# A change to a kernel

A Trainium2 kernel in raw Bass. Each change is traced through the code before it is run; then its result is given, and at the end why.

## The inputs

From the reference program:

~~~python
D_MODEL = 2048
BATCH = 1
SEQ = 256
DEPTH = 2
CHUNK = 64
N_A_LAYERS = DEPTH // 2
N_B_LAYERS = DEPTH - N_A_LAYERS
HG_KDIM = 128
HG_HEADS = D_MODEL // HG_KDIM
HG_VDIM = D_MODEL // HG_HEADS
HG_FDIM = HG_HEADS * HG_KDIM
HG_BLOCK = CHUNK // 4
FOX_HDIM = 128
FOX_HEADS = D_MODEL // FOX_HDIM
Q_BLOCK = 128
FORGET_BIAS_INIT = 2.0
EPS = 1e-6
DEPTH_2 = 1
RNN_WIDTH = D_MODEL
RNN_BLOCKS = 16
CONV_WIDTH = 4
RG_C = 8.0
N_HEADS = 16
HEAD_DIM = D_MODEL // N_HEADS
KV_RANK = 512
IDX_HEADS = 16
IDX_DIM = 64
TOPK_MAX = 256
PEER_HEADS = 8
PEER_KEYS = 128
PEER_EXPERTS = PEER_KEYS * PEER_KEYS
PEER_QDIM = 256
PEER_TOPK = 16
PEER_CHUNK = 128
SPLITS = (RNN_WIDTH, N_HEADS * HEAD_DIM, KV_RANK, IDX_HEADS * IDX_DIM, IDX_DIM, IDX_HEADS, D_MODEL, D_MODEL)
IN_WIDTH = sum(SPLITS)
_drawn_inputs = setup_inputs
def setup_inputs(seed=0):
    out = dict(first_inputs(seed))
    for name, value in second_inputs(seed + 1).items():
        if name != "x":
            out[name + "_2"] = value
    return out
def setup_inputs(seed=0):
    import zlib
    import numpy as np
    out = dict(_drawn_inputs(seed))
    spreads = {}
    factors = {'k_norm_w': 3.372,
     'b_q_norm_w': 3.721,
     'b_out_norm_w': 2.962,
     'rg_ba_2': 19.397,
     'rg_bx_2': 11.483,
     'kv_norm_g_2': 4.129,
     'idx_ln_g_2': 3.333,
     'idx_ln_b_2': 5.631,
     'conv_b_2': 3.027,
     'norm_ffn_g_2': 3.403}
    for name, (base, spread) in spreads.items():
        noise = np.random.default_rng([zlib.crc32(name.encode()), seed]).standard_normal(out[name].shape)
        drawn = base * np.exp(spread * noise) if base else spread * noise
        out[name] = __import__('jax').numpy.asarray(drawn.astype(out[name].dtype))
    for name, factor in factors.items():
        out[name] = (out[name] * factor).astype(out[name].dtype)
    return out
~~~

## The kernel

This version passes the check below. Parts that the changes do not touch are left out, as marked.

~~~python
from contextlib import ExitStack
import concourse.bass as bass
from concourse import mybir
ALU = mybir.AluOpType
ACT = mybir.ActivationFunctionType
AX = mybir.AxisListType
F32 = mybir.dt.float32
F32R = mybir.dt.float32r
F16 = mybir.dt.float16
U32 = mybir.dt.uint32
ds = bass.ds
P = 128
D = 2048
T = 256
KC = D // P
NT = T // P
HEADS = 16
PAIRS = HEADS // 2
G = 2 * P
W2 = 2 * T
EPS = 1e-6
HD_SCALE = float(P) ** -0.5
# ... lines 23 to 27 left out
KV_RANK = 512
RC = KV_RANK // P
IDX_HEADS = 16
IDX_DIM = 64
TOPK = min(256, T // 4)
RG_C = 8.0
FG_ROWS = 3 * HEADS
PEER_HEADS = 8
PEER_TOPK = 16
PEER_EXPERTS = P * P
SLOTS_PER_TOKEN = PEER_HEADS * PEER_TOPK
BJ = 32
BLOCKS = P // BJ
# ... lines 41 to 51 stand in the diff
    "U3": [n for n in range(TURNS + 1) if n % 2 == 1 or n >= TURNS],
    "V2": [20, 22, 24, 26, 28, 29, 30, 31],
    "V3": [n for n in range(27) if n % 8 != 7],
}
ROW_AT = {}
# ... lines 57 to 62 stand in the diff
LOWER_ROWS_SUM_AT = 2
G_SCALE = 2.0 ** 14
FH = KC // 2
PRM = {}
for _n in ("a_norm", "a_lb", "a_onorm", "kv_norm", "b_norm", "b_onorm", "mix", "cw0", "cw1", "cw2", "cw3",
           "cb", "ba", "bx", "lam", "ffn", "fin"):
# ... lines 69 to 74 left out
NPRM = PRM["idx_b"] + 1
# ... lines 76 to 78 left out
_n = 0
for _k, _v in UNITS.items():
# ... lines 81 to 89 left out
PAIRED = BLOCKS - 2
SUM_BANKS = {0: (6, 2, 3, 7, 4, 5, 0, 1), 1: (6, 4, 5, 7, 0, 1, 2, 3), 3: (2, 3, 6, 7, 4, 5, 0, 1)}
# ... lines 92 to 103 left out
def program(nc, x_fm, prm_h, f_bias_h, w_in_a, w_out_a, w_fgate, w_kv, w_in_b, w_out_b, w_latent, w_ikey, w_iquery, w_in_c,
            rg_wa, rg_wx, w_uk, w_uv, w_out_c, w_q, keys1, keys2, peer_u, peer_v, peer_u_rows, out):
    ctx = ExitStack()
    with ctx:
        def sb_in(stack, name, shape, dt=F32):
            return stack.enter_context(nc.sbuf_tensor(name, shape, dt))
        def sem(name):
            return ctx.enter_context(nc.semaphore(name))
        def sb(name, shape, dt=F32):
            return sb_in(ctx, name, shape, dt)
        xT = sb("xT", [P, KC, T])
# ... lines 115 to 119 left out
        eps = sb("eps", [P, 1])
        qw = sb("qw", [P, 1])
        m = ExitStack()
        raw = sb_in(m, "raw", [P, RAW, KC * P])
# ... lines 124 to 150 stand in the diff
        vf = sq[:, 1, :].rearrange("p (j t) -> p j t", j=2)
        kw_fm = sq[:, 1, 0:T]
        sp = sb_in(layers, "sp", [P, 8, KC])
        B = [ctx.enter_context(nc.psum_tensor(f"bank{b}", [P, 512], F32)) for b in range(8)]
        w_loaded = [sem(f"w_loaded{s}") for s in range(RAW)]
        hi_ready = sem("hi_ready")
        lo_ready = sem("lo_ready")
        mm_done = sem("mm_done")
        sp_passed = sem("sp_passed")
        params_in = sem("params_in")
        first_half_in = sem("first_half_in")
        x_in = [sem(f"x_in{c}") for c in range(4)]
# ... lines 163 to 175 left out
        ul_ready = sem("ul_ready")
        hf_ready = sem("hf_ready")
        hh_ready = sem("hh_ready")
        hl_ready = sem("hl_ready")
        mixed = sem("mixed")
        oh_ready = sem("oh_ready")
        ol_ready = sem("ol_ready")
        def per_stage(stage, names):
            return {n: sem(f"{stage}_{n}") for n in names.split()}
        sA = per_stage("A", "z_scaled fz_read qz_ready vf_ready vt_done v_ready sig_ready gate_read f_ready lv_done at_ready o_done o_read "
                            "osq_ready oss_done ors_ready")
# ... lines 187 to 201 stand in the diff
        q_a = sb_in(m, "q_a", [P, W2])
        QL = [sb_in(m, f"QL{n}", [P, W2]) for n in range(LEVELS + 1)]
        KL = [sb_in(m, f"KL{n}", [P, W2]) for n in range(LEVELS + 1)]
        TL = [sb_in(m, f"TL{n}", [P, W2 >> n]) for n in range(LEVELS)]
# ... lines 206 to 288 left out
        crs = sb_in(x, "crs", [P, T])
# ... lines 290 to 292 left out
        kst = sb_in(x, "kst", [P, 4, NT])
        kiT = sb_in(x, "kiT", [P, T])
        qi = sb_in(x, "qi", [P, 2, W2])
        relu = sb_in(x, "relu", [P, 4, SC])
        epsv_c = sb_in(x, "epsv_c", [P, T])
# ... lines 298 to 338 left out
        tops = sb_in(r, "tops", [P, NT, PEER_HEADS, PEER_TOPK])
        place = sb_in(r, "place", [P, NT, 2, SLOTS_PER_TOKEN])
# ... lines 341 to 370 stand in the diff
        x.close()
        rows = [sb_in(m, f"rows{n}", [P, D // 2]) for n in range(2)]
        x = ExitStack()
        ident_r = sb_in(x, "ident_r", [P, P], F32R)
# ... lines 375 to 382 stand in the diff
        def col(name, j):
            return prm[:, ds(j + PRM[name], 1)] if not isinstance(j, int) else prm[:, PRM[name] + j:PRM[name] + j + 1]
# ... lines 385 to 412 left out
        def _(eng):
# ... lines 414 to 467 left out
            for n, k_ in enumerate((keys1, keys2)):
                eng.dma_start(keys[:, n, :], k_).then_inc(sQ["keys_in"], 16)
            row("Q", w_q, KC)
            def block_of(name, table, b):
                with eng.Fori(0, BJ // PER_PAIR) as i:
# ... lines 473 to 478 stand in the diff
                eng.dma_start(out[:, 4 * g:4 * g + 4, :], xT[:, 4 * g:4 * g + 4, :]).then_inc(sQ["stored"], 16)
            eng.wait_ge(sQ["stored"], 16 * 4)
        @block.gpsimd
        def _(eng):
# ... lines 483 to 515 left out
                last = eng.memset(KL[n][:, :], 0.0)
            last.then_inc(consts_ready, 1)
# ... lines 518 to 524 stand in the diff
                eng.tensor_tensor(z, z_parts[:, n % 2, 0:DENSE], z_parts[:, n % 2, DENSE:2 * DENSE], ALU.add).then_inc(sQ["z_step"], 1)
            def fetch_row(n):
                if n >= 4 * ROWS:
                    return
                if n >= 2:
# ... lines 530 to 545 stand in the diff
                    if (name, b, n) == ("U", 1, 1):
                        eng.wait_ge(sQ["slots_step"], 4)
# ... lines 548 to 552 left out
        def _(eng):
# ... lines 554 to 672 left out
            def a_levels(i):
# ... lines 674 to 681 left out
                for l in range(LEVELS):
                    h = 1 << l
                    bank, at = (B[5 + l // 2], (l % 2) * T) if l < 6 else (B[3], 0)
# ... lines 685 to 795 left out
            s = sX
            u = BASE["X"]
            first_unscaled("C", u, latent_bank(0))
# ... lines 799 to 812 stand in the diff
                    n = 4 * g + q
                    if past_zero(n - 3):
                        eng.wait_ge(sX["relu_ready"], n - 3)
                    pr = slice(IDX_DIM * (q % 2), IDX_DIM * (q % 2 + 1))
# ... lines 817 to 820 left out
                    last.then_inc(sX["rel_done"], 1)
            for g in range(4):
                bank = 3 if g % 2 == 0 else 2
                if past_zero(g - 1):
                    eng.wait_ge(s["qi_ready"], g - 1)
# ... lines 826 to 837 stand in the diff
            eng.wait_ge(sX["ckv_ready"], 1)
            def last_index_scores():
# ... lines 840 to 941 left out
            def spread(b, i, c):
                n = i * PER_PAIR + (b * TURNS + c)
                eng.wait_ge(s["pairs_ready"], n + 1)
                if past_zero(n - 1):
                    eng.wait_ge(s["gated"], n - 1)
# ... lines 947 to 949 left out
                last.then_inc(s["g_done"], 1)
            def turn_tokens(c):
                if c == 0:
                    eng.wait_ge(hl_ready, SPLIT_AT["Q"] + FH)
                if past_zero(c - 1):
# ... lines 955 to 966 stand in the diff
                last.then_inc(s["row_sums_step"], 1)
            def dots(b, i, c):
                n = i * PER_PAIR + (b * BJ + c)
                if past_zero(n - 1):
                    eng.wait_ge(s["z_step"], (n - 1) * 2)
# ... lines 972 to 1010 left out
            def value_products(bank, k, c, j, n, opens, closes):
                for e in range(2):
                    w_h, w_l = wh[k % RAW][:, j * FH + 2 * n + e, :], low_rows(k, j * FH + 2 * n + e)
                    out_ = bank[:, e * T:e * T + DENSE]
# ... lines 1015 to 1028 left out
            def v_block(b):
# ... lines 1030 to 1042 left out
                def half(f):
                    q = 2 * b + f
                    ends = b == BLOCKS - 1 and f == 1
# ... lines 1046 to 1133 left out
        def _(eng):
            def rsqrt(out, src, scale, bias=eps):
                if bias is None:
                    eng.activation(out, src, ACT.Ln, scale=scale)
                else:
                    eng.activation(out, src, ACT.Ln, bias=bias[0:out.shape[0], 0:1], scale=scale)
                eng.drain()
                return eng.activation(out, out, ACT.Exp, scale=-0.5)
# ... lines 1142 to 1314 left out
            def softmax_exp(s, i, prob, nmax, rsum):
                eng.wait_ge(s["nmax_ready"], i + 1)
                for j in range(2):
                    for t in range(NT):
                        p = prob[:, j, t * P:t * P + (t + 1) * P]
                        last = eng.activation(p, p, ACT.Exp, bias=nmax[:, 2 * j + t:2 * j + t + 1],
                                              accum_out=rsum[:, 2 * j + t:2 * j + t + 1])
# ... lines 1322 to 1386 left out
            u = BASE["X"]
            for n in range(2):
                eng.wait_ge(mm_done, 2 * (u + 2 + n + 1))
                for c in (n, n + 2):
# ... lines 1391 to 1411 stand in the diff
                for q in range(4):
                    n = 4 * g + q
                    eng.wait_ge(s["rel_done"], n + 1)
                    if past_zero(n - 3):
                        eng.wait_ge(s["relu_used"], n - 3)
                    eng.activation(relu[:, n % 4, :], B[4 + n % 4][:, 0:SC], ACT.Relu).then_inc(s["relu_ready"], 1)
            for g in range(4):
# ... lines 1419 to 1421 left out
                eng.activation(qi[:, g % 2, :], B[3 if g % 2 == 0 else 2][:, :], ACT.Copy,
                               scale=float(IDX_DIM) ** -0.5).then_inc(s["qi_ready"], 1)
# ... lines 1424 to 1427 left out
            def c_body(i, first, final=False):
# ... lines 1429 to 1448 left out
                eng.activation(qT_c[:, :, :].rearrange("p h t -> p (h t)"), B[1][:, :], ACT.Copy,
                               scale=HD_SCALE).then_inc(s["q_ready"], 1)
# ... lines 1451 to 1507 left out
            def keep_low_gates(b, i, c):
                n = i * PER_PAIR + (b * TURNS + c)
                eng.wait_ge(s["g_done"], n + 1)
                if past_zero(n - 1):
# ... lines 1512 to 1518 stand in the diff
                    last_turn = isinstance(i, int) and i > 0
                    if b >= 1 and not (last_turn and (c == PER_PAIR - 1 or i * PER_PAIR + c >= TURNS)):
                        keep_low_gates(b - 1, i, c)
                    if last_turn and c == PER_PAIR - 1 and b >= 1:
                        eng.wait_ge(s["gated"], b * TURNS)
                        act_high(b - 1, 0, 0)
                    eng.wait_ge(mm_done, unit(i, BASE[f"U{b}"] + c, 2, 2))
                    z = acts[b % 2][:, ds(i * PER_PAIR + c, 1), :].rearrange("p o t -> p (o t)")
                    eng.activation(z_parts[:, c % 2, :], B[DOT_BANK[b] + c % 2][:, 0:2 * DENSE], ACT.Copy).then_inc(s["z_step"], 1)
# ... lines 1528 to 1538 left out
            def act_high(b, f, c):
                eng.wait_ge(mm_done, unit(f * 2, BASE[f"V{b}"] + c, 2, -2))
                eng.activation(ah[c % 2][:, 0:2, :], acts[b % 2][:, 2 * c:2 * c + 2, :], ACT.Copy).then_inc(s["ah_ready"], 1)
            def final_squares(f, pairs_):
                for n in pairs_:
                    g = f * FH // 2 + n
                    eng.wait_ge(s["x_added"], ADDED[2 * BLOCKS - 2 + f] + (2 * n + 2 if f == 0 else max(2 * n + 2, FH - 3)))
                    eng.activation(xsq[:, g, :], chunk(xT, 2 * g, 2), ACT.Square).then_inc(s["xsq_ready"], 1)
                    if g < KC // 2 - 1:
                        eng.drain()
# ... lines 1549 to 1554 stand in the diff
                    if b == BLOCKS - 2 and n < TURNS:
# ... lines 1556 to 1562 stand in the diff
                        eng.wait_ge(s["gated"], BLOCKS * TURNS)
# ... lines 1564 to 1569 stand in the diff
                if name == "U":
                    gelus(b, 0)
                    with eng.Fori(1, BJ // PER_PAIR - 1) as i:
                        gelus(b, i)
                    gelus(b, BJ // PER_PAIR - 1)
                else:
# ... lines 1576 to 1579 left out
            eng.activation(rstd[:, :], B[SUM_BANKS[BLOCKS - 1][1]][:, 0:T], ACT.Sqrt, bias=eps[:, 0:1], scale=1.0 / D).then_inc(s["last_norm_step"], 1)
            for g in (1, 3):
                eng.wait_ge(s["y_ready"], g + 1)
                eng.dma_start(out[:, 4 * g:4 * g + 4, :], xT[:, 4 * g:4 * g + 4, :]).then_inc(s["stored"], 16)
        @block.vector
        def _(eng):
# ... lines 1586 to 1792 left out
            def a_masks(i, first, end):
# ... lines 1794 to 1801 left out
                for l in range(first, end):
                    h, nb = 1 << l, P >> (l + 1)
                    bank, at = (B[5 + l // 2], (l % 2) * T) if l < 6 else (B[3], 0)
# ... lines 1805 to 1957 left out
            stream_norm("C")
            s = sX
# ... lines 1960 to 1968 stand in the diff
            eng.tensor_scalar(kst[:, 3, :], kst[:, 0, :], -1.0 / IDX_DIM, None, ALU.mult)
            eng.drain()
# ... lines 1971 to 1994 stand in the diff
                for c in lows_at.get(n, ()):
                    low_part(0, u + c)
                eng.wait_ge(s["relu_ready"], n + 1)
# ... lines 1998 to 2002 left out
                last.then_inc(s["relu_used"], 1)
# ... lines 2004 to 2198 left out
            def gate(b, i, c, after=None):
# ... lines 2200 to 2207 left out
                eng.tensor_tensor(part, g_sum[c % 2][:, :, :], part, ALU.mult).then_inc(s["gated"], 1)
                if after is not None:
                    gate_rows(*after)
            def act_low(b, f, c):
                eng.wait_ge(s["ah_ready"], f * (BJ // 2) + (b * BJ + c + 1))
                eng.tensor_tensor(al[c % 2][:, :, :], acts[b % 2][:, 2 * c:2 * c + 2, :], ah[c % 2][:, 0:2, :].bitcast(F32),
                                  ALU.subtract).then_inc(s["al_ready"], 1)
# ... lines 2215 to 2227 stand in the diff
                for n, bits in enumerate((96, 30, 1)):
                    eng.tensor_scalar(row_bits[:, n, :], row_key2[:, :], bits, None, ALU.bitwise_and)
                eng.scalar_tensor_tensor(out=row_number[:, 0, :], in0=key1, scalar=2.0 * P, in1=row_number[:, 2, :], op0=ALU.mult, op1=ALU.add)
# ... lines 2231 to 2235 left out
                eng.scalar_tensor_tensor(out=row_parts[:, 1, :], in0=row_parts[:, 1, :], scalar=1.0 * P, in1=row_parts[:, 2, :], op0=ALU.mult, op1=ALU.add)
                eng.drain()
                eng.scalar_tensor_tensor(out=row_number[:, 2, :], in0=row_parts[:, 0, :], scalar=2.0 * P, in1=row_parts[:, 1, :], op0=ALU.mult, op1=ALU.add)
                eng.drain()
# ... lines 2240 to 2246 stand in the diff
                    return
                g = ROW_AT[stage, n]
                kind, r = g // ROWS, g % ROWS
                row = rows[g % 2]
                eng.wait_ge(row_in[g % 2], 16 * (g // 2 + 1))
                if kind < 2:
                    if r == 0:
                        eng.wait_ge(s["x_in"], 16 * GROUPS * (kind + 1))
                    last = eng.scalar_tensor_tensor(out=row[:, :], in0=row[:, :], scalar=1.0, in1=x_half[:, :], op0=ALU.mult, op1=ALU.mult,
                                                    accum_out=row_dot[:, kind, r:r + 1])
                elif r == 0:
                    last = eng.tensor_scalar(row_sum[:, :], row[:, :], row_act[:, 0:1], None, ALU.mult)
                else:
                    eng.drain()
                    last = eng.scalar_tensor_tensor(out=row_sum[:, :], in0=row[:, :], scalar=row_act[:, r:r + 1], in1=row_sum[:, :],
                                                    op0=ALU.mult, op1=ALU.add)
                last.then_inc(s["row_taken"], 1)
                if kind >= 2 and r == ROWS - 1:
# ... lines 2265 to 2278 stand in the diff
                for n in range(BJ):
                    u = BASE[f"U{b + 1}"] + n + 2
# ... lines 2281 to 2287 left out
            def add_experts(b, f, first=0, end=None):
                q = 2 * b + f
                if b == PAIRED:
                    for n in range(SUMS[q]):
                        bank_done(b, f, n)
                        x_ = xT[:, f * FH + 2 * n:f * FH + 2 * n + 2, 0:DENSE]
                        eng.tensor_tensor(x_, dense_sums(B[PAIR_BANKS[f][n]]), x_, ALU.add).then_inc(s["x_added"], 1)
                else:
                    for m in range(first, FH if end is None else end):
                        bank_done(b, f, m)
                        x_, bank = xT[:, f * FH + m, 0:DENSE], B[SUM_BANKS[b][m]]
                        eng.tensor_tensor(x_, bank[:, 0:DENSE], x_, ALU.add)
                        eng.drain()
                        eng.tensor_tensor(x_, bank[:, DENSE:2 * DENSE], x_, ALU.add).then_inc(s["x_added"], 1)
            def bank_done(b, f, n):
# ... lines 2303 to 2352 left out
            eng.wait_ge(s["slots_step"], 2)
# ... lines 2354 to 2358 left out
            scaled_pairs = scaled[:, :].rearrange("p (a two) -> p a two", two=2)
            eng.tensor_copy(gT[:, :, 0, :], scaled_pairs)
            eng.drain()
            eng.tensor_tensor(gT[:, :, 1, :], scaled_pairs, gT[:, :, 0, :], ALU.subtract)
            eng.drain().then_inc(s["slots_step"], 1)
            for c in range(2):
                hot_rows(0, 0, c)
                eng.drain()
                gate_rows(0, 0, c)
                eng.drain()
# ... lines 2369 to 2446 left out
~~~

## The check

Each version is built for the chip and then run in the instruction-level simulator with its race detector on. The run must end, and the outputs must be finite and agree with the reference within bounds. A version can fail by a data race, a semaphore race, a deadlock, NaN or inf, wrong values, a read of memory that it has not written, or a refusal by the build. The simulator fills memory that was never written with NaN and refuses most reads of bytes that still belong to an earlier tile.

## Change 1, to the kernel above

~~~diff
--- before.py
+++ after.py
@@ -41,11 +41,16 @@
 TG = T // BJ
 GROUPS = 4
 LAST = P // GROUPS
-DENSE = T - LAST
+MORE = 16
+MORE_GROUPS = P // MORE
+ROWED = LAST + MORE
+DENSE = T - ROWED
 TURNS = DENSE // TG
 ROWS = SLOTS_PER_TOKEN // GROUPS
+MORE_ROWS = SLOTS_PER_TOKEN // MORE_GROUPS
+ALL_ROWS = ROWS + MORE_ROWS
 ROW_TURNS = {
-    "U1": [n for n in range(3, BJ) if n % 2 == 1 or n >= TURNS],
+    "U1": [n for n in range(5, BJ) if n % 2 == 1 or n >= TURNS],
     "V0": [n for n in range(BJ) if n % 4 != 3 and n != 20 or n == 23],
     "U2": [n for n in range(BJ) if n % 2 == 1 or n >= TURNS - 2],
     "V1": [0, 1, 2, 4] + [n for n in range(9, BJ) if n % 4 != 3],
@@ -57,6 +62,21 @@
 for _k, _v in ROW_TURNS.items():
     for _n in _v:
         ROW_AT[_k, _n] = len(ROW_AT)
+assert len(ROW_AT) == 4 * ROWS
+MORE_TURNS = {
+    "V0": [n for n in range(BJ) if n % 8 in (0, 2, 3, 5, 6)],
+    "V1": [n for n in range(16) if n % 4 != 3] + [n for n in range(20, 30) if n != 24],
+    "V2": [n for n in range(13) if n % 2 == 0] + [n for n in range(20, BJ) if n % 2 == 0],
+    "V3": [n for n in range(23) if n % 5 in (0, 2)],
+}
+MORE_AT = {}
+for _k, _v in MORE_TURNS.items():
+    for _n in _v:
+        MORE_AT[_k, _n] = len(MORE_AT)
+assert len(MORE_AT) == 4 * MORE_ROWS
+MORE_GELU_AT = 17
+MORE_GATED_AT = 17
+MORE_IN_PLACE = range(MORE_AT["V2", 0], MORE_AT["V3", 0])
 X_ROWS_AT = 9
 ROWS_DOTTED_AT = 5
 ROWS_GATED_AT = 8
@@ -124,27 +144,23 @@
         m.close()
         wl = sb("wl", [P, RAW, KC * P], F32R)
         wh = [sb(f"wh{n}", [P, KC, P], F32R) for n in range(RAW)]
-        iota = sb("iota", [P, P])
-        prm = sb("prm", [P, NPRM])
-        sb("prm_offset", [P, 16])
-        fbias = sb("fbias", [FG_ROWS, 1])
-        ident = sb("ident", [P, P])
+        lb = sb("lb", [P, KC])
+        omlb = sb("omlb", [P, KC])
+        rg_c = sb("rg_c", [P, KC])
         ones = sb("ones", [P, P])
         ones_r = sb("ones_r", [P, P], F32R)
         pacer = ones[:, :].bitcast(F16)
-        lb = sb("lb", [P, KC])
-        omlb = sb("omlb", [P, KC])
-        rg_c = sb("rg_c", [P, KC])
         spare = sb("spare", [P, 16])
+        sb("prm_offset", [P, 16])
+        fbias = sb("fbias", [FG_ROWS, 1])
         m = ExitStack()
-        row_of = sb_in(m, "row_of", [P, 4, ROWS], U32)
-        row_gate = sb_in(m, "row_gate", [P, ROWS])
-        row_dot = sb_in(m, "row_dot", [P, 2, ROWS])
-        row_act = sb_in(m, "row_act", [P, ROWS])
-        token_of = sb_in(m, "token_of", [P, LAST])
+        x_more = sb_in(m, "x_more", [P, D // 2])
         m.close()
+        iota = sb("iota", [P, P])
         tri = sb("tri", [P, SC])
         rstd = sb("rstd", [P, T])
+        ident = sb("ident", [P, P])
+        prm = sb("prm", [P, NPRM])
         layers = ExitStack()
         oT = sb_in(layers, "oT", [P, KC, T])
         sq = sb_in(layers, "sq", [P, 2, W2])
@@ -187,15 +203,16 @@
         sF = per_stage("F", "ones_ready sum_high sum_low forget_step rtok_step kss_done kvar_ready krs_ready kn_ready "
                             "qss_done qrs_ready qn_ready vf_ready vt_done v_ready sig_ready gate_read sel_ready s_done "
                             "nmax_ready e_done p_ready pt_done pt_ready o_done o_read oss_done ors_ready")
-        sX = per_stage("X", "csq_ready css_done cvar_ready crs_ready ckv_ready ckv_high ckv_low kwf_ready kwt_done kw_ready kc_ready krs_ready "
-                            "kn_ready kt_done kt_ready qi_ready rel_done relu_ready relu_used")
+        sX = per_stage("X", "css_step ckv_ready ckv_high ckv_low kw_step "
+                            " qi_ready rel_done relu_ready relu_used")
         sC = per_stage("C", "small_in kvw_high kvw_low xr_read xc_ready rg_done ri_read la_ready ex_ready prod_ready root_ready q_ready "
                             "kv_done kT_ready v_ready rsig_ready asig_ready mix_ready s_done nmax_ready e_done "
                             "p_ready pt_done pt_ready o_done o_read")
         sQ = per_stage("Q", "keys_in kt_done kt_ready qp_ready sc_done sc_ready sub_ready gexp_ready slots_step "
-                            "x_turned x_kept x_out x_in row_taken row_acts_step row_sums_step z_step z_read pairs_ready g_done g_low_ready gated ah_ready al_ready bank_done x_added "
+                            "x_turned x_kept x_out x_in more_x_in more_step more_by_gpsimd more_by_scalar row_taken row_acts_step row_sums_step z_step z_read pairs_ready g_done g_low_ready gated ah_ready al_ready bank_done x_added "
                             "xsq_ready last_norm_step y_weighed y_ready stored")
         row_in = [sem(f"row_in{n}") for n in range(2)]
+        more_in = sem("more_in")
         m = ExitStack()
         f0 = sb_in(m, "f0", [P, W2])
         k0 = sb_in(m, "k0", [P, W2])
@@ -341,30 +358,44 @@
         gsum = sb_in(r, "gsum", [P, 2, PEER_HEADS])
         r.close()
         act_odd = sb_in(m, "act_odd", [P, BJ, DENSE])
+        rows_more = sb_in(m, "rows_more", [P, D // 2])
         acts = [act, act_odd]
         hot_a = [sb_in(m, f"hot_a{n}", [P, TG // 2, P, 2], F16) for n in range(2)]
         hot_b = [sb_in(m, f"hot_b{n}", [P, TG // 2, BJ, 2], F16) for n in range(2)]
         gates_b = [sb_in(m, f"gates_b{n}", [P, TG // 2, 2, BJ, 2], F16) for n in range(2)]
         iota_h = sb_in(m, "iota_h", [P, P, 2], F16)
+        x = ExitStack()
+        left_of = [sb_in(x, "left0", [P, 2, W2])]
+        x.close()
         ahl = [sb_in(m, "ahl0", [P, 2, W2], F32R)]
         x = ExitStack()
-        z_parts = sb_in(x, "z_parts", [P, 2, 2 * DENSE])
+        z_parts = sb_in(x, "z_parts", [P, 2, W2])[:, :, 0:2 * DENSE]
+        x.close()
+        x = ExitStack()
+        left_of.append(sb_in(x, "left1", [P, 2, W2]))
         x.close()
         ahl.append(sb_in(m, "ahl1", [P, 2, W2], F32R))
         ah, al = [t[:, :, 0:DENSE] for t in ahl], [t[:, :, DENSE:2 * DENSE] for t in ahl]
+        left = [t[:, j, 2 * DENSE:W2].bitcast(d).rearrange("p (k r) -> p k r", k=2) for t, j, d in
+                ((left_of[0], 0, U32), (left_of[0], 1, U32), (left_of[1], 0, F32), (left_of[1], 1, F32))]
+        row_dot = left[2]
+        row_gate, row_act = left[3][:, 0, :], left[3][:, 1, :]
         slotT = sb_in(m, "slotT", [P, 2, T], F16)
         gT = sb_in(m, "gT", [P, T // 2, 2, 2], F16)
+        x = ExitStack()
+        more_scaled = sb_in(x, "more_scaled", [P, D // 2])
+        x.close()
         g_low = [sb_in(m, f"g_low{n}", [P, BJ, TG]) for n in range(2)]
         x = ExitStack()
         scaled = sb_in(x, "scaled", [P, T])
         x.close()
         g_sum = [sb_in(m, f"g_sum{n}", [P, BJ, TG]) for n in range(2)]
         x = ExitStack()
-        row_keys = sb_in(x, "row_keys", [P, 2, ROWS])
-        row_key2 = sb_in(x, "row_key2", [P, ROWS], U32)
-        row_bits = sb_in(x, "row_bits", [P, 3, ROWS], U32)
-        row_parts = sb_in(x, "row_parts", [P, 3, ROWS])
-        row_number = sb_in(x, "row_number", [P, 4, ROWS])
+        row_keys = sb_in(x, "row_keys", [P, 2, ALL_ROWS])
+        row_key2 = sb_in(x, "row_key2", [P, ALL_ROWS], U32)
+        row_bits = sb_in(x, "row_bits", [P, 3, ALL_ROWS], U32)
+        row_parts = sb_in(x, "row_parts", [P, 3, ALL_ROWS])
+        row_number = sb_in(x, "row_number", [P, 4, ALL_ROWS])
         x.close()
         x = ExitStack()
         x_turned = sb_in(x, "x_turned", [P, D])
@@ -375,8 +406,10 @@
         x.close()
         x_half = sb_in(m, "x_half", [P, D // 2])
         row_sum = x_half
+        token_of = sb_in(m, "token_of", [P, LAST])
+        token_more = sb_in(m, "token_more", [P, MORE])
         m.close()
-        x_rows = nc.dram_tensor("x_rows", (LAST, D), F32, kind="Internal").ap()
+        x_rows = nc.dram_tensor("x_rows", (ROWED, D), F32, kind="Internal").ap()
         xsq = act[:, :, :].rearrange("p k n -> p (k n)")[:, 0:KC * T].rearrange("p (g n) -> p g n", g=KC // 2)
         hd = hh[:, :, 0:DENSE]
         unscaled = {"A": (uh_a, hl), "F": (kh, kl), "C": (uh_c, ul_c), "Q": (uh_q, ul_q)}
@@ -473,6 +506,20 @@
                     for c in range(PER_PAIR):
                         load(i, BASE[f"{name}{b}"] + c, one(table, i * PER_PAIR + (b * BJ + c)))
             for name, b in PEER_ORDER:
+                if (name, b) == ("U", 1):
+                    eng.wait_ge(sQ["x_out"], 16)
+                    eng.wait_ge(sQ["slots_step"], 1)
+                    eng.sem_inc(sp_passed, 1)
+                    for q in range(MORE_GROUPS):
+                        slots = slice(q * MORE_ROWS, (q + 1) * MORE_ROWS)
+                        eng.dma_start(row_keys[q * MORE:(q + 1) * MORE, :, ROWS:ALL_ROWS],
+                                      place[P - ROWED:P - LAST, NT - 1, :, slots]).then_inc(sQ["keys_in"], 16)
+                        eng.dma_start(row_gate[q * MORE:(q + 1) * MORE, ROWS:ALL_ROWS],
+                                      tops[P - ROWED:P - LAST, NT - 1].rearrange("p h k -> p (h k)")[:, slots]).then_inc(sQ["keys_in"], 16)
+                if (name, b) == ("V", 0):
+                    eng.wait_ge(sQ["slots_step"], 4)
+                    for q in range(MORE_GROUPS):
+                        eng.dma_start(x_more[q * MORE:(q + 1) * MORE, :], x_rows[0:MORE, 0:D // 2]).then_inc(sQ["more_x_in"], 16)
                 block_of(name, peer_u if name == "U" else peer_v, b)
             for g in (0, 2):
                 eng.wait_ge(sQ["y_ready"], g + 1)
@@ -518,7 +565,7 @@
             v_rows = peer_v.rearrange("u p (j d) -> (u p j) d", j=2)
             def tokens_in(f):
                 for q in range(GROUPS):
-                    eng.dma_start(x_half[q * LAST:(q + 1) * LAST, :], x_rows[:, f * D // 2:(f + 1) * D // 2]).then_inc(sQ["x_in"], 16)
+                    eng.dma_start(x_half[q * LAST:(q + 1) * LAST, :], x_rows[MORE:ROWED, f * D // 2:(f + 1) * D // 2]).then_inc(sQ["x_in"], 16)
             def add_dots(b, n):
                 z = acts[b % 2][:, n, :]
                 eng.wait_ge(sQ["z_step"], 2 * (b * BJ + n) + 1)
@@ -530,16 +577,68 @@
                     eng.wait_ge(sQ["row_taken"], n - 1)
                 kind, r = n // ROWS, n % ROWS
                 eng.indirect_dma_start(out=rows[n % 2][:, :], out_offset=None, in_=peer_u_rows if kind < 2 else v_rows,
-                                       in_offset=bass.IndirectOffsetOnAxis(ap=row_of[:, kind, r:r + 1], axis=0)).then_inc(row_in[n % 2], 16)
+                                       in_offset=bass.IndirectOffsetOnAxis(ap=left[kind // 2][:, kind % 2, r:r + 1], axis=0)).then_inc(row_in[n % 2], 16)
                 if n == ROWS + 1:
                     tokens_in(1)
+            def fetch_more(g):
+                kind, r = g // MORE_ROWS, g % MORE_ROWS
+                eng.indirect_dma_start(out=rows_more[:, :], out_offset=None, in_=peer_u_rows if kind < 2 else v_rows,
+                                       in_offset=bass.IndirectOffsetOnAxis(ap=left[kind // 2][:, kind % 2, ROWS + r:ROWS + r + 1], axis=0)).then_inc(more_in, 16)
+            def more_dot(g):
+                kind, r = g // MORE_ROWS, g % MORE_ROWS
+                eng.wait_ge(more_in, 16 * (g + 1))
+                if g > 0:
+                    eng.wait_ge(sQ["more_by_scalar"], g)
+                if r == 0 and kind == 0:
+                    eng.wait_ge(sQ["more_x_in"], 16 * MORE_GROUPS)
+                if r == 0 and kind == 1:
+                    eng.wait_ge(sQ["x_out"], 16 + 16 * MORE_GROUPS)
+                eng.tensor_tensor(more_scaled[:, :], rows_more[:, :], x_more[:, :], ALU.mult)
+                eng.drain().then_inc(sQ["more_by_gpsimd"], 1)
+                if kind == 0 and r == MORE_ROWS - 1:
+                    for q in range(MORE_GROUPS):
+                        eng.dma_start(x_more[q * MORE:(q + 1) * MORE, :], x_rows[0:MORE, D // 2:D]).then_inc(sQ["x_out"], 16)
+                fetch_more(g + 1)
+            def more_gates():
+                eng.wait_ge(sQ["more_by_scalar"], 2 * MORE_ROWS)
+                eng.tensor_tensor(row_dot[:, 0, ROWS:ALL_ROWS], row_dot[:, 0, ROWS:ALL_ROWS], row_dot[:, 1, ROWS:ALL_ROWS],
+                                  ALU.add).then_inc(sQ["more_step"], 1)
+                eng.wait_ge(sQ["more_step"], 2)
+                eng.tensor_tensor(row_act[:, ROWS:ALL_ROWS], row_act[:, ROWS:ALL_ROWS], row_gate[:, ROWS:ALL_ROWS],
+                                  ALU.mult).then_inc(sQ["more_step"], 1)
+            def more_sum(g):
+                r = g % MORE_ROWS
+                in_place, ends = g in MORE_IN_PLACE, r == MORE_ROWS - 1
+                eng.wait_ge(sQ["more_by_scalar"], g + 1)
+                if not in_place and not ends:
+                    fetch_more(g + 1)
+                if r > 0:
+                    eng.tensor_tensor((rows_more if ends else x_more)[:, :], (rows_more if in_place else more_scaled)[:, :], x_more[:, :], ALU.add)
+                eng.drain().then_inc(sQ["more_step" if ends else "more_by_gpsimd"], 1)
+                if in_place and not ends:
+                    fetch_more(g + 1)
+            def take_more(g):
+                if g < 2 * MORE_ROWS:
+                    more_dot(g)
+                else:
+                    more_sum(g)
             for name, b in PEER_ORDER:
                 for n in range(BJ):
                     if name == "U":
                         add_dots(b, n)
+                    if (name, b, n) == ("V", 0, 0):
+                        eng.wait_ge(sQ["gated"], TURNS)
+                        fetch_more(0)
+                    if (name, b, n) == ("V", PAIRED, BJ // 2 + LOWER_ROWS_SUM_AT + 2):
+                        eng.wait_ge(sQ["row_sums_step"], 3)
+                        fetch_more(3 * MORE_ROWS)
+                    if (f"{name}{b}", n) in MORE_AT:
+                        take_more(MORE_AT[f"{name}{b}", n])
+                    if (name, b, n) == ("V", 1, MORE_GATED_AT):
+                        more_gates()
                     if (name, b, n) == ("U", 0, X_ROWS_AT):
                         eng.wait_ge(sQ["x_kept"], PER_PAIR)
-                        eng.dma_start(x_rows, x_turned[0:LAST, :]).then_inc(sQ["x_out"], 16)
+                        eng.dma_start(x_rows, x_turned[0:ROWED, :]).then_inc(sQ["x_out"], 16)
                     if (name, b, n) == ("U", 0, X_ROWS_AT + 3):
                         eng.wait_ge(sQ["x_out"], 16)
                         tokens_in(0)
@@ -799,14 +898,14 @@
             for c in range(1, RC):
                 product(0, u + c, latent_bank(c), uh_c, ul_c, None, None, c == 1)
             product(0, u + RC, B[2][:, 0:T], hh, hl, (hl_ready, SPLIT_AT["C"]))
-            eng.wait_ge(s["csq_ready"], 1)
+            eng.wait_ge(s["css_step"], 1)
             for c in range(RC):
                 last = eng.matmul(B[4][:, 0:T], ones[:, :], csq[:, c, :], start=(c == 0), stop=(c == RC - 1))
-            last.then_inc(s["css_done"], 1)
-            eng.wait_ge(s["kwf_ready"], 1)
+            last.then_inc(s["css_step"], 1)
+            eng.wait_ge(s["kw_step"], 1)
             for t in range(NT):
                 last = eng.transpose(B[5][:, t * P:(t + 1) * P], kw_fm[:, t * P:(t + 1) * P], ident[:, :])
-            last.then_inc(s["kwt_done"], 1)
+            last.then_inc(s["kw_step"], 1)
             def index_scores(g):
                 eng.wait_ge(sX["qi_ready"], g + 1)
                 for q in range(4):
@@ -826,12 +925,12 @@
                 for j in range(2):
                     product(0, u + RC + 1 + 2 * g + j, B[bank][:, j * T:(j + 1) * T], hh, hl, None, None, j == 0)
                 if g == 0:
-                    eng.wait_ge(s["kn_ready"], 1)
+                    eng.wait_ge(s["kw_step"], 6)
                     for t in range(NT):
                         last = eng.transpose(B[5][:, t * P:(t + 1) * P], kdup[:, t].rearrange("p a d -> p (a d)"), ident[:, :])
-                    last.then_inc(s["kt_done"], 1)
+                    last.then_inc(s["kw_step"], 1)
                 if g == 1:
-                    eng.wait_ge(s["kt_ready"], 1)
+                    eng.wait_ge(s["kw_step"], 8)
                 if g >= 1:
                     index_scores(g - 1)
             s = sC
@@ -955,12 +1054,16 @@
                     eng.wait_ge(s["x_kept"], c - 1)
                 for n in range(2):
                     k = 2 * c + n
-                    out_ = B[6 + c % 2][0:LAST, n * P:(n + 1) * P]
+                    out_ = B[6 + c % 2][0:ROWED, n * P:(n + 1) * P]
                     eng.matmul(out_, hh[:, k, DENSE:T], ident_r[:, :], start=True, stop=False)
                     last = eng.matmul(out_, hl[:, k, DENSE:T], ident_r[:, :], start=False, stop=True)
                 last.then_inc(s["x_turned"], 1)
             def row_sums(f, bank):
                 eng.wait_ge(s["row_sums_step"], 3 * f + 1)
+                eng.wait_ge(s["more_step"], f + 4)
+                for c in range(FH):
+                    eng.matmul(B[bank][:, FH * LAST + c * MORE:FH * LAST + (c + 1) * MORE], rows_more[:, c * P:(c + 1) * P],
+                               token_more[:, :], start=True, stop=True)
                 for c in range(FH):
                     last = eng.matmul(B[bank][:, c * LAST:(c + 1) * LAST], row_sum[:, c * P:(c + 1) * P], token_of[:, :],
                                       start=True, stop=True)
@@ -1391,21 +1494,21 @@
                     last = eng.activation(csq[:, c, :], latent_bank(c), ACT.Square)
                 if n == 0:
                     high_part(0, u + 5)
-            last.then_inc(s["csq_ready"], 1)
+            last.then_inc(s["css_step"], 1)
             high_part(0, u + 6)
             eng.wait_ge(mm_done, 2 * (u + RC + 1))
-            eng.activation(kw_fm, B[2][:, 0:T], ACT.Copy).then_inc(s["kwf_ready"], 1)
+            eng.activation(kw_fm, B[2][:, 0:T], ACT.Copy).then_inc(s["kw_step"], 1)
             high_part(0, u + 7)
-            eng.wait_ge(s["kwt_done"], 1)
+            eng.wait_ge(s["kw_step"], 2)
             eng.activation(kw[:, :, :], B[5][:, 0:NT * P].rearrange("p (t n) -> p t n", t=NT)[:, :, 0:IDX_DIM + IDX_HEADS],
-                           ACT.Copy).then_inc(s["kw_ready"], 1)
-            eng.wait_ge(s["cvar_ready"], 1)
-            rsqrt(crs[:, :], crs[:, :], 1.0 / KV_RANK, None).then_inc(s["crs_ready"], 1)
-            eng.wait_ge(s["kc_ready"], 1)
+                           ACT.Copy).then_inc(s["kw_step"], 1)
+            eng.wait_ge(s["css_step"], 3)
+            rsqrt(crs[:, :], crs[:, :], 1.0 / KV_RANK, None).then_inc(s["css_step"], 1)
+            eng.wait_ge(s["kw_step"], 4)
             for t in range(NT):
                 eng.activation(kdup[:, t, 0, :], kc[:, t, :], ACT.Square, accum_out=kst[:, 1, t:t + 1])
             eng.drain()
-            rsqrt(kst[:, 2, :], kst[:, 1, :], 1.0 / IDX_DIM).then_inc(s["krs_ready"], 1)
+            rsqrt(kst[:, 2, :], kst[:, 1, :], 1.0 / IDX_DIM).then_inc(s["kw_step"], 1)
             eng.wait_ge(s["ckv_ready"], 1)
             eng.activation(ckv_h[:, :, :], ckvT[:, :, :], ACT.Copy).then_inc(s["ckv_high"], 1)
             def index_relu(g):
@@ -1512,7 +1615,7 @@
                     eng.wait_ge(s["gated"], n - 1)
                 eng.activation(g_low[c % 2][:, :, :], gate_sums(c, 1), ACT.Copy, scale=1.0 / G_SCALE).then_inc(s["g_low_ready"], 1)
             def keep_tokens(c):
-                eng.activation(x_turned[0:LAST, 2 * c * P:2 * (c + 1) * P], B[6 + c % 2][0:LAST, 0:2 * P],
+                eng.activation(x_turned[0:ROWED, 2 * c * P:2 * (c + 1) * P], B[6 + c % 2][0:ROWED, 0:2 * P],
                                ACT.Copy).then_inc(s["x_kept"], 1)
             def gelus(b, i):
                 for c in range(PER_PAIR):
@@ -1549,6 +1652,22 @@
                         for c in (2 * g, 2 * g + 1):
                             last = eng.activation(xT[:, c, :], xT[:, c, :], ACT.Copy, scale=col("fin", c))
                         last.then_inc(s["y_weighed"], 1)
+            def weigh_more(b, n):
+                if (f"V{b}", n) in MORE_AT:
+                    g = MORE_AT[f"V{b}", n]
+                    kind, r = g // MORE_ROWS, g % MORE_ROWS
+                    if kind < 2:
+                        eng.wait_ge(s["more_by_gpsimd"], g + 1)
+                        eng.activation(more_scaled[:, :], more_scaled[:, :], ACT.Copy,
+                                       accum_out=row_dot[:, kind, ROWS + r:ROWS + r + 1]).then_inc(s["more_by_scalar"], 1)
+                    else:
+                        eng.wait_ge(more_in, 16 * (g + 1))
+                        if kind == 2 and r == 0:
+                            eng.wait_ge(s["more_step"], 3)
+                        elif r > 1 and g not in MORE_IN_PLACE:
+                            eng.wait_ge(s["more_by_gpsimd"], g - (kind - 2))
+                        out_ = x_more if r == 0 else rows_more if g in MORE_IN_PLACE else more_scaled
+                        eng.activation(out_[:, :], rows_more[:, :], ACT.Copy, scale=row_act[:, ROWS + r:ROWS + r + 1]).then_inc(s["more_by_scalar"], 1)
             def v_highs(b):
                 act_high(b, 0, 1)
                 for n in range(BJ):
@@ -1556,7 +1675,10 @@
                         keep_low_gates(b + 1, 0, n)
                     if b == 1 and n == ROWS_GATED_AT - 1:
                         eng.wait_ge(s["row_acts_step"], 1)
-                        eng.activation(row_act[:, :], row_dot[:, 0, :], ACT.Gelu).then_inc(s["row_acts_step"], 1)
+                        eng.activation(row_act[:, 0:ROWS], row_dot[:, 0, 0:ROWS], ACT.Gelu).then_inc(s["row_acts_step"], 1)
+                    if b == 1 and n == MORE_GELU_AT:
+                        eng.wait_ge(s["more_step"], 1)
+                        eng.activation(row_act[:, ROWS:ALL_ROWS], row_dot[:, 0, ROWS:ALL_ROWS], ACT.Gelu).then_inc(s["more_step"], 1)
                     if n + 2 < BJ:
                         act_high(b, (n + 2) // (BJ // 2), (n + 2) % (BJ // 2))
                     if b == BLOCKS - 2 and n == BJ - 1:
@@ -1564,6 +1686,7 @@
                         act_high(b + 1, 0, 0)
                     if b < BLOCKS - 1 or n < BJ - 3:
                         high_part(0, BASE[f"V{b}"] + n + 3)
+                    weigh_more(b, n)
                     if b == BLOCKS - 1 and BJ // 2 + 4 <= n < BJ // 2 + 4 + FH // 2:
                         final_squares(0, [n - BJ // 2 - 4])
             for name, b in PEER_ORDER:
@@ -1960,9 +2083,9 @@
             u = BASE["X"]
             for c in range(5, 7):
                 low_part(0, u + c)
-            eng.wait_ge(s["css_done"], 1)
-            eng.tensor_tensor(crs[:, :], B[4][:, 0:T], epsv_c[:, :], ALU.add).then_inc(s["cvar_ready"], 1)
-            eng.wait_ge(s["kw_ready"], 1)
+            eng.wait_ge(s["css_step"], 2)
+            eng.tensor_tensor(crs[:, :], B[4][:, 0:T], epsv_c[:, :], ALU.add).then_inc(s["css_step"], 1)
+            eng.wait_ge(s["kw_step"], 3)
             for t in range(NT):
                 eng.tensor_reduce(kst[:, 0, t:t + 1], kw[:, t, 0:IDX_DIM], AX.X, ALU.add)
             eng.drain()
@@ -1971,24 +2094,24 @@
             for t in range(NT):
                 eng.tensor_scalar(kc[:, t, :], kw[:, t, 0:IDX_DIM], kst[:, 3, t:t + 1], None, ALU.add)
                 eng.tensor_scalar(kw[:, t, IDX_DIM:], kw[:, t, IDX_DIM:], float(IDX_HEADS) ** -0.5, None, ALU.mult)
-            eng.drain().then_inc(s["kc_ready"], 1)
+            eng.drain().then_inc(s["kw_step"], 1)
             low_part(0, u + 7)
-            eng.wait_ge(s["crs_ready"], 1)
+            eng.wait_ge(s["css_step"], 4)
             for c in range(RC):
                 last = eng.scalar_tensor_tensor(out=ckvT[:, c, :], in0=latent_bank(c),
                                                 scalar=col("ckv", c), in1=crs[:, :], op0=ALU.mult, op1=ALU.mult)
             last.then_inc(s["ckv_ready"], 1)
-            eng.wait_ge(s["krs_ready"], 1)
+            eng.wait_ge(s["kw_step"], 5)
             for t in range(NT):
                 for a in range(2):
                     last = eng.tensor_scalar(kdup[:, t, a, :], kc[:, t, :], kst[:, 2, t:t + 1], None, ALU.mult)
-            last.then_inc(s["kn_ready"], 1)
+            last.then_inc(s["kw_step"], 1)
             eng.memset(iscore[:, :], 0.0)
             low_part(0, u + 8)
             eng.wait_ge(s["ckv_high"], 1)
             eng.tensor_tensor(ckv_l[:, :, :], ckvT[:, :, :], ckv_h[:, :, :].bitcast(F32), ALU.subtract).then_inc(s["ckv_low"], 1)
-            eng.wait_ge(s["kt_done"], 1)
-            eng.tensor_scalar(kiT[:, :], B[5][:, 0:T], col("idx_g", 0), col("idx_b", 0), ALU.mult, ALU.add).then_inc(s["kt_ready"], 1)
+            eng.wait_ge(s["kw_step"], 7)
+            eng.tensor_scalar(kiT[:, :], B[5][:, 0:T], col("idx_g", 0), col("idx_b", 0), ALU.mult, ALU.add).then_inc(s["kw_step"], 1)
             low_part(0, u + 9)
             lows_at = {0: (10, 11), 4: (12, 13), 8: (14,), 12: (15,)}
             for n in range(IDX_HEADS):
@@ -2215,13 +2338,15 @@
             def routed_rows():
                 eng.wait_ge(s["x_out"], 16)
                 for q in range(GROUPS):
-                    eng.tensor_copy(row_keys[q * LAST:(q + 1) * LAST, :, :], place[P - LAST:P, NT - 1, :, q * ROWS:(q + 1) * ROWS])
-                    eng.tensor_copy(row_gate[q * LAST:(q + 1) * LAST, :],
+                    eng.tensor_copy(row_keys[q * LAST:(q + 1) * LAST, :, 0:ROWS], place[P - LAST:P, NT - 1, :, q * ROWS:(q + 1) * ROWS])
+                    eng.tensor_copy(row_gate[q * LAST:(q + 1) * LAST, 0:ROWS],
                                     tops[P - LAST:P, NT - 1].rearrange("p h k -> p (h k)")[:, q * ROWS:(q + 1) * ROWS])
                 eng.drain()
             def row_numbers():
                 key1, key2 = row_keys[:, 0, :], row_keys[:, 1, :]
                 eng.tensor_reduce(token_of[:, :], ident[:, :].rearrange("p (q t) -> p t q", q=GROUPS), AX.X, ALU.add)
+                eng.tensor_reduce(token_more[:, :], ident[:, :].rearrange("p (q t) -> p t q", q=MORE_GROUPS), AX.X, ALU.add)
+                eng.wait_ge(s["keys_in"], 16 * 2 + 2 * 16 * MORE_GROUPS)
                 eng.tensor_copy(row_key2[:, :], key2)
                 eng.tensor_scalar(row_number[:, 2, :], key2, 2.0, None, ALU.mult)
                 eng.drain()
@@ -2240,7 +2365,8 @@
                 eng.tensor_scalar(row_number[:, 1, :], row_number[:, 0, :], 1.0, None, ALU.add)
                 eng.tensor_scalar(row_number[:, 3, :], row_number[:, 2, :], 2.0 * D, None, ALU.add)
                 eng.drain()
-                eng.tensor_copy(row_of[:, :, :], row_number[:, :, :])
+                for n in range(2):
+                    eng.tensor_copy(left[n], row_number[:, 2 * n:2 * n + 2, :])
                 eng.drain().then_inc(s["slots_step"], 1)
             def take_row(stage, n):
                 if (stage, n) not in ROW_AT:
@@ -2265,14 +2391,16 @@
                     eng.drain().then_inc(s["row_sums_step"], 1)
             def rows_dotted():
                 eng.drain()
-                eng.tensor_tensor(row_dot[:, 0, :], row_dot[:, 0, :], row_dot[:, 1, :], ALU.add).then_inc(s["row_acts_step"], 1)
+                eng.tensor_tensor(row_dot[:, 0, 0:ROWS], row_dot[:, 0, 0:ROWS], row_dot[:, 1, 0:ROWS], ALU.add).then_inc(s["row_acts_step"], 1)
             def rows_gated():
                 eng.wait_ge(s["row_acts_step"], 2)
-                eng.tensor_tensor(row_act[:, :], row_act[:, :], row_gate[:, :], ALU.mult)
+                eng.tensor_tensor(row_act[:, 0:ROWS], row_act[:, 0:ROWS], row_gate[:, 0:ROWS], ALU.mult)
                 eng.drain()
             def add_rows(f, bank):
                 eng.wait_ge(s["row_sums_step"], 3 * f + 2)
-                x_ = xT[:, f * FH:(f + 1) * FH, DENSE:T]
+                more_ = xT[:, f * FH:(f + 1) * FH, DENSE:DENSE + MORE]
+                eng.tensor_tensor(more_, B[bank][:, FH * LAST:FH * ROWED].rearrange("p (c t) -> p c t", t=MORE), more_, ALU.add)
+                x_ = xT[:, f * FH:(f + 1) * FH, DENSE + MORE:T]
                 eng.tensor_tensor(x_, B[bank][:, 0:FH * LAST].rearrange("p (c t) -> p c t", t=LAST), x_, ALU.add).then_inc(s["row_sums_step"], 1)
             def gate_turns(b):
                 eng.wait_ge(s["z_read"], (b + 1) * BJ)
~~~

### Trace

1. The diff in order.
   - Constants: `ROWED` = 48, `DENSE` 224→208, `TURNS` 28→26, `MORE_ROWS` = 16, `ALL_ROWS` = 48. `ROW_TURNS["U1"]` starts at 5, and `MORE_TURNS`/`MORE_AT` are new.
   - SBUF: constants are reordered and `x_more` overlays them. The `left` views sit in the tails of `ahl`. `more_scaled` overlays `g_low` and `g_sum`. `rows_more`, `token_more` and wider `row_*` scratch are added.
   - Semaphores: the X names merge into `css_step` and `kw_step`. `more_in`, `more_x_in`, `more_step`, `more_by_gpsimd` and `more_by_scalar` are new.
   - Sync: DMAs of keys, gates and `x_more`.
   - GpSimd: `fetch_more`, `more_dot`, `more_gates`, `more_sum`.
   - Tensor: `ROWED`-row transposes and 16-column products in `row_sums`.
   - Scalar: `weigh_more` and a second gelu. Vector: column ranges, `token_more`, `add_rows`.

2. `MORE_AT` counts. V0 has 5·4 = 20 turns (g 0–19). V1 has 12 + 9 = 21 (20–40), V2 has 7 + 6 = 13 (41–53) and V3 has 10 (54–63). The total is 64, so the assert holds. Kind 1 ends at g = 31, V1 n = 14. The gelu and `more_gates` fall at n = 17, and kind 2 starts at n = 20. The order is sound.

3. `ROW_AT` counts with `TURNS` = 26. U1 has odd 5..31 (14) plus 26, 28, 30, which is 17. V0 has 24. U2 uses `n >= TURNS - 2` = 24, so 16 odd plus 24, 26, 28, 30, which is 20. V1 has 4 + 17 = 21. U3 is `range(27)`, 13 odd plus 26, which is 14. V2 has 8 and V3 has 24. The sum is 128, so the second assert holds too.

4. Does the boundary between kinds still fall where the gating expects it? Before, U1 + V0 + U2 = 17 + 24 + 19 = 60, so V1's `[0, 1, 2, 4]` took g = 60, 61, 62, 63. Kind 1 then ended at n = 4, just ahead of `ROWS_DOTTED_AT = 5`. Now the sum is 61, so those turns take g = 61, 62, 63, 64. U3's one turn fewer hides the shift from the assert.

5. The effect of g = 64 at V1 n = 4: `kind, r = g // ROWS, g % ROWS` gives kind 2, r = 0. Vector executes `tensor_scalar(row_sum[:, :], row[:, :], row_act[:, 0:1], None, ALU.mult)`. Columns 0:32 of `row_act` are written only by Scalar's `activation(row_act[:, 0:ROWS], row_dot[:, 0, 0:ROWS], ACT.Gelu)` at n = `ROWS_GATED_AT - 1` = 7, followed by `rows_gated`. The Vector lines that place these calls are left out, but the unchanged constants are 5 and 8, and Scalar's gelu waits for `row_acts_step` 1 from `rows_dotted`. The Scalar write therefore cannot precede turn 4.

6. Is it a race? Vector reads at turn 4. Its `rows_dotted` comes later, after `eng.drain()`, and its increment is what lets Scalar write. Read and write are ordered, only in the wrong order. Between these two no wait is missing and nothing deadlocks.

7. What does the read return? `row_act` is `left[3][:, 1, :]`, the last 48 elements of the second half of `left1`, the bytes that `ahl1` also covers. `al` stops at 2·`DENSE` = 416, and `z_parts` is sliced to 416 as well. So no peer-stage line writes column 0 earlier, and the bytes hold what earlier layers left there. Their layout is partly left out. In raw Bass, stacked tensors reuse bytes freely, so those bytes likely hold leftover finite data of an earlier tensor, and the simulator refuses most reads of such bytes.

8. Can the result absorb it? The first term is never recomputed: g = 65 at n = 9 adds `row_act[:, 1:2]` onto `row_sum`. For the last 32 tokens, slots 0, 32, 64 and 96 get a stale weight in output half 0. Those are first places of heads 0, 2, 4 and 6, probably large terms. Kind 3 (g = 96, V2 n = 20) reads correct activations, so half 1 is intact.

9. `more_scaled` over the gate buffers: 4096 bytes equal two `g_low` (2048) plus two `g_sum` (2048). V0's first fetch waits `gated` ≥ 26. For V1, `add_dots` of U2's last turn follows Scalar's wait `gated` ≥ 2·26. In V2, where gates for block 3 run, `MORE_IN_PLACE` = 41..53 avoids the buffer. Scalar waits for all gates before V3.

10. The `more_by_gpsimd` count skips g = 47, whose increment goes to `more_step`. At g = 34 Scalar waits 34, which is increments for g 0–33. At g = 54 it waits 53, which is 54 turns less one. Both match.

11. `rows_more` reuse: an in-place turn fetches only after `eng.drain()`. Otherwise GpSimd waits `more_by_scalar` before fetching, so Scalar has finished reading. At V2 n = 20 the `row_sums_step` ≥ 3 wait comes before g = 48 is fetched, so half 0 has left `rows_more`.

12. Scratch widths: `row_keys` through `row_number` take 624·4 = 2496 bytes against 2048 of `g_sum`, spilling 448 bytes onto `x_turned` and `rows[0]`. `routed_rows` waits `x_out` ≥ 16, so `x_turned` has been read out. A printed wait for `slots_step` 4 stands at U1 n = 1; the first row fetch's own lines are left out. The key DMAs total 16·2 + 2·16·8, as the added wait says.

13. PSUM: `row_sums` uses 8·32 + 8·16 = 384 columns of 512, in disjoint columns, each product a complete group. GpSimd touches only SBUF. Merged `kw_step` runs 1 to 8 and `css_step` 1 to 4, each step waiting for its predecessor, so no two increments compete.

14. `x_more` takes 4096 bytes: `iota` 512, `tri` 1536, `rstd` 1024, `ident` 512 and the first 512 of `prm`. Its DMA waits `slots_step` 4, after `token_of` and `token_more` have read `ident`. Where `fin` lies in `prm` depends on left-out lines.

15. Weighing: the read of `row_act[:, 0:1]` at V1 n = 4 precedes its first writer on every schedule. The forecast is finite wrong values in the last 32 tokens, first half of the features. A report of a read of memory that it has not written is the alternative.

Verdict before the run: it gives wrong values (chance of passing: 7 in 100).

### Result

The version failed with a data race.

~~~text
RaceCondition: Single-core race (core 0)
WRITE(hot_b0) without proper synchronization with prior op READ(place) that updates Q_keys_in to 112, but this WRITE only waited on Q_keys_in >= 32. The prior op is SDMA packets on HWDGE queue of SP (qSPDynamicHW) engines 0,1,2,3,4,5,6,7,8,9,10,11,12,13,14,15 (#363 on engine 0).
Prior Instruction I-756 :  SP DMACopy out=[dt.float32@row_keys_set+3104:[[96, 16], [48, 2], [1, 16]]] in=[dt.float32@place_set+41248:[[512, 16], [128, 2], [1, 16]]] queue=qSPDynamicHW mode=Copy oob_is_err=True cce_op=AluOpType.bypass single_packet=False ant_dge_precooked=False  update:S[Q_keys_in]+=16
Current Instruction I-25663 : DVE TensorTensor out=[dt.float16@hot_b0_set:[[256, 128], [1, 256]]] in=[dt.float16@iota_h_set:[[256, 128], [0, 4], [1, 64]], dt.float16@slotT_set+256:[[512, 128], [2, 4], [0, 32], [1, 2]]] op=AluOpType.is_equal 
~~~

## Trying a fix

The DVE write of `hot_b0` is `hot_rows(0, 0, 0)`: its `slotT_set+256` source starts at token 0. It reuses bytes of `place`. The added SP loop still reads `place`: after 32 from the keys, q = 0 and 1 bring `Q_keys_in` to 96, and q = 2's first DMA to 112. Vector waits for all 288 only in `row_numbers`; the message shows only 32 counted here. By sizes, `tops` and the rest of `place` lie under `hot_a` and `hot_b`, so one wait before the first `hot_rows` suffices. A like slip: `more_sum(40)` reads `more_scaled` in V1, and no printed wait keeps U3's `g_low` writes behind it. Step 4's extra U2 turn also needs moving to U3, restoring 60 rows before V1.

~~~diff
--- before.py
+++ after.py
@@ -53,7 +53,7 @@
     "U1": [n for n in range(5, BJ) if n % 2 == 1 or n >= TURNS],
     "V0": [n for n in range(BJ) if n % 4 != 3 and n != 20 or n == 23],
-    "U2": [n for n in range(BJ) if n % 2 == 1 or n >= TURNS - 2],
+    "U2": [n for n in range(BJ) if n % 2 == 1 or n >= TURNS],
     "V1": [0, 1, 2, 4] + [n for n in range(9, BJ) if n % 4 != 3],
-    "U3": [n for n in range(TURNS + 1) if n % 2 == 1 or n >= TURNS],
+    "U3": [n for n in range(TURNS + 1) if n % 2 == 1 or n >= TURNS - 2],
     "V2": [20, 22, 24, 26, 28, 29, 30, 31],
     "V3": [n for n in range(27) if n % 8 != 7],
@@ -1692,4 +1692,6 @@
             for name, b in PEER_ORDER:
                 if name == "U":
+                    if b == BLOCKS - 1:
+                        eng.wait_ge(sQ["more_by_gpsimd"], MORE_AT["V2", 0])
                     gelus(b, 0)
                     with eng.Fori(1, BJ // PER_PAIR - 1) as i:
@@ -2490,4 +2492,5 @@
             eng.tensor_tensor(gT[:, :, 1, :], scaled_pairs, gT[:, :, 0, :], ALU.subtract)
             eng.drain().then_inc(s["slots_step"], 1)
+            eng.wait_ge(s["keys_in"], 16 * 2 + 2 * 16 * MORE_GROUPS)
             for c in range(2):
                 hot_rows(0, 0, c)
~~~

The new wait covers all sixteen added DMAs before any overlay write. SP had issued the 112 DMA before this write and waits for nothing between the rest, so a deadlock is unlikely. The counter reaches 41 in V1, before U3. Row turns total 17 + 24 + 19 + 21 + 15 + 8 + 24 = 128, with g = 63 at V1 n = 4 and g = 95 at U3 n = 26. Left-out waits around `x_more` and the new row tiles could hide another race. Chance of passing: 64 in 100.

The patched version failed with a data race.

~~~text
RaceCondition: Single-core race (core 0)
WRITE(g_low0) without proper synchronization with prior op WRITE(more_scaled) which is Activation instruction #1568, but this WRITE is only synchronized with Activation instructions through #1565.
Prior Instruction I-21639 : ACT Activation wait:S[Q_more_by_gpsimd]>=20 out=[dt.float32@more_scaled_set:[[1024, 128], [1, 1024]], dt.float32@left1_set+499:[[1024, 128], [1, 1]]] in=[dt.float32@more_scaled_set:[[1024, 128], [1, 1024]], 0, 1, 0] func=ActivationFunctionType.Copy  update:S[Q_more_by_scalar]++1
Current Instruction I-21645 : ACT Activation wait:S[Q_gated]>=25 out=[dt.float32@g_low0_set:[[256, 128], [1, 256]]] in=[dt.float32@bank6_set+32:[[512, 128], [1, 32], [64, 8]], 0, 0.00006103515625, 0] func=ActivationFunctionType.Copy  update:S[Q_g_low_ready]++1
~~~

### A second try, on top of the first

The `hot_b0` report is gone and another race shows: the first patch treated the overlay of `more_scaled` on `g_low` only at U3. The prior activation, waiting for `more_by_gpsimd` 20, is `weigh_more` for g = 19, at V0 n = 30. It writes `more_scaled` in place. The current one waits for `gated` 25, so n is 26 in `keep_low_gates`: block 1, turn 0, in U2, writing `g_low0`. Both run on Scalar, but it is synchronized only through #1565, not the prior #1568. Queue order alone does not finish the earlier write. Placing `more_scaled` over the gate buffers set this off. A repair can let Scalar wait for its twentieth `more_by_scalar` before U2's gates. U3 is covered already: `more_sum(40)` waits for Scalar's forty-first increment, and Scalar waits for `more_by_gpsimd` 41.

~~~diff
--- before.py
+++ after.py
@@ -1692,4 +1692,6 @@
             for name, b in PEER_ORDER:
                 if name == "U":
+                    if b == 2:
+                        eng.wait_ge(sQ["more_by_scalar"], MORE_AT["V1", 0])
                     if b == BLOCKS - 1:
                         eng.wait_ge(sQ["more_by_gpsimd"], MORE_AT["V2", 0])
~~~

`MORE_AT["V1", 0]` is 20, and all twenty increments come from activations Scalar issued in V0, so this wait needs nothing later and cannot deadlock. It completes the write of g = 19 before `keep_low_gates` touches either `g_low` buffer. Vector's `g_sum` writes are likely behind `g_low_ready`, though those lines are left out. V2, V3 and the final norm over `x_more` were not reached in the report, so a further hidden race remains possible. Chance of passing: 57 in 100.

The patched version passed the check.

The second run no longer reports `hot_b0`, which bears out the `keys_in` wait of the first try; the last run confirms the wait for the twentieth `more_by_scalar`. The patch cures both reported races by ordering. The U3 wait and the two row-turn hunks were tested by no run alone, nor was the patched version run on a chip. Given up are overlaps: `hot_rows` with the key DMAs, U2's start with the V0 tail, and U3's start with the V1 tail. The wait left in `row_numbers` is now redundant.

## Why change 1 failed

A write must wait for earlier reads of the same bytes by another engine or DMA queue, under whatever name they were allocated. Before change 1 the only copies out of `place` and `tops` into `row_keys` and `row_gate` were Vector's own, followed by a drain. The wait in `row_numbers` guarded the use of the copies, not the bytes they came from.

A chip would be exposed too: the Trainium skill's DMA page makes the full completion count the ordering available. A late read could take fp16 one-hot data as keys and lead to wrong table rows (not run).

The second fault has the same rule between two writes of Scalar to the same bytes: the later must wait for the earlier one's completion. Before change 1 no `more_scaled` shared these bytes, so no such wait was needed.

The trace in hindsight. Step 12 went wrong. It followed the destination `row_keys` and closed on the count: "The key DMAs total 16·2 + 2·16·8, as the added wait says." It never asked who next overwrites the source. The diff showed the SP read of `place[P - ROWED:P - LAST, NT - 1, :, slots]`, and the message shows `hot_b0` on those bytes.

Step 12 also misplaced the scratch. `row_keys` to `row_number` are allocated after `g_sum`, and that stack is closed before `x_turned`, so all 2496 bytes lie over `x_turned` and `rows[0]`, none over `g_sum`. Its remark on the `x_out` wait still applies.

Step 9 was incomplete. It checked that gating ends before `more_scaled` is written, but not that `more_scaled` is finished before the next gating in U2 and U3. The second run reported U2. For U3 no run reports a race; there the patched version makes Scalar wait for `more_by_gpsimd` ≥ `MORE_AT["V2", 0]` = 41.

Step 11 gives a wrong reason for the dot turns: there GpSimd itself reads `rows_more`, and its `eng.drain()` before `fetch_more(g + 1)` protects the read; Scalar reads only `more_scaled`.

The fault of steps 4 and 5 recounts correctly: 17 + 24 + 20 = 61. No run shows it. The patched version lacks it: U2 gives 19, so the sum is 60, and U3 gives 15, which keeps the total at 128.

To carry over. When a copy out of a released buffer runs on a DMA queue or an engine other than the one that later overwrites it, check that the first overwrite is ordered after the copy's completion, for a DMA its full completion count. A wait before the copied data is used does not give that order. To carry over as well: when a new SBUF buffer overlays one that is used in turns, check both directions, and count an engine's own earlier write as one that needs a wait or an explicit drain.
